# A change to a kernel

A Trainium2 kernel in raw Bass. Each change is traced through the code before it is run; then its result is given, and at the end why.

## The inputs

From the reference program:

~~~python
D_MODEL = 2048
BATCH = 1
SEQ = 256
DEPTH = 1
MEM_LEN = 256
EPS = 1e-6
NEG_INF = -1e30
ROPE_THETA = 500000.0
Q_BLOCK = 128
DA_HEADS = 8
DA_DK = 64
DA_DV = 2 * DA_DK
NSA_HEADS = 16
NSA_GROUPS = 4
NSA_HPG = NSA_HEADS // NSA_GROUPS
NSA_DK = 64
CMP_LEN = 32
CMP_STRIDE = 16
CMP_HIDDEN = 128
SEL_LEN = 64
SEL_TOPK = 16
WINDOW = 512
FORCE_BONUS = 100.0
ROPE_DIM = DA_DK // 4
X_HEADS = 4
X_DH = 128
PEER_HEADS = 8
PEER_NKEYS = 128
PEER_EXPERTS = PEER_NKEYS * PEER_NKEYS
PEER_DQ = 256
PEER_TOPK = 16
PEER_CHUNK = 128
SPLIT_SIZES = (DA_HEADS * 2 * DA_DK, DA_HEADS * 2 * DA_DK, DA_HEADS * DA_DV,
               NSA_HEADS * NSA_DK, 6 * NSA_GROUPS * NSA_DK, NSA_HEADS * 3, 2 * D_MODEL)
IN_COLS = sum(SPLIT_SIZES)
SPLIT_POINTS = [int(o) for o in np.cumsum(SPLIT_SIZES)[:-1]]
kernel_name = 'hybrid_diffattn_nsa_peer_block'
~~~

The reference program's inputs, by name, type and shape:

~~~text
x: float32 [1, 256, 2048]
mem: float32 [1, 256, 2048]
positions: int32 [1, 256]
norm_mix_g: float32 [1, 2048]
w_in: float32 [1, 2048, 9776]
da_lambda_q1: float32 [1, 64]
da_lambda_k1: float32 [1, 64]
da_lambda_q2: float32 [1, 64]
da_lambda_k2: float32 [1, 64]
da_subln_g: float32 [1, 128]
nsa_cmp_pos: float32 [1, 32, 64]
nsa_cmpk_w1: float32 [1, 2048, 128]
nsa_cmpk_w2: float32 [1, 128, 64]
nsa_cmpv_w1: float32 [1, 2048, 128]
nsa_cmpv_w2: float32 [1, 128, 64]
w_branch_da: float32 [1, 1024, 2048]
w_branch_nsa: float32 [1, 1024, 2048]
w_out: float32 [1, 2048, 2048]
norm_x_g: float32 [1, 2048]
norm_mem_g: float32 [1, 2048]
w_xq: float32 [1, 2048, 512]
w_xkv: float32 [1, 2048, 1024]
w_xo: float32 [1, 512, 2048]
norm_ffn_g: float32 [1, 2048]
peer_wq: float32 [1, 2048, 2048]
peer_keys1: float32 [1, 128, 128]
peer_keys2: float32 [1, 128, 128]
peer_u: float32 [1, 16384, 2048]
peer_v: float32 [1, 16384, 2048]
norm_final_g: float32 [2048]
~~~

## The kernel

This version passes the check below. Parts that the changes do not touch are left out, as marked.

~~~python
import math
from contextlib import ExitStack
import numpy as np
import concourse.bass as bass
from concourse import mybir
F32 = mybir.dt.float32
U32 = mybir.dt.uint32
I32 = mybir.dt.int32
F32R = mybir.dt.float32r
ALU = mybir.AluOpType
ACT = mybir.ActivationFunctionType
AX = mybir.AxisListType
P = 128
D = 2048
S = 256
C = S // P
KT = D // P
NW = 512
PIECES = 8
KS = KT // PIECES
# ... lines 21 to 29 left out
NG_COLS = N_H * 3
# ... lines 31 to 38 left out
X_H, X_DH = 4, 128
X_SCALE = X_DH ** -0.5
PH, PK, NKEYS = 8, 16, 128
UNITS = PH * C
HW = 2 * NKEYS
HK = KS * NW // HW
HP = PIECES // 2
T_KV, T_QKV, T_NG, T_BG, T_BR, T_WO, T_XQ, T_XO, T_PQ = 0, 2, 13, 14, 22, 26, 30, 31, 32
N_TILES = 36
N_QKV, N_BG, N_BR, N_WO, N_PQ = 11, 8, 4, 4, 4
A_PQ = T_XO
H_MEM, H_X, H_OT, H_MIX, H_X2, H_OX, H_X3 = 0, 8, 16, 24, 32, 40, 42
# ... lines 51 to 59 stand in the diff
LAG = 2
# ... lines 61 to 66 stand in the diff
def raw_slot(g):
    if g < 2 * HP:
        return 11 + g
    return g if g < 11 else (g - 11) % 8
# ... lines 71 to 84 left out
        self.eng, self.sem, self.n, self.var, self.per = eng, sem, 0, None, 0
# ... lines 86 to 95 left out
def block_program(nc, x, mem, positions, norm_mix_g, w_in, lq1, lk1, lq2, lk2, subln_g, cmp_pos, ck1, ck2,
# ... lines 97 to 99 left out
    with ctx:
        def sb(name, shape, dt=F32):
            return ctx.enter_context(nc.sbuf_tensor(name, shape, dt))
        def sem(name):
            return ctx.enter_context(nc.semaphore(name))
# ... lines 105 to 127 left out
        xn3 = xn3_t[:, :, :]
# ... lines 129 to 143 left out
        later = big[:, 4 * D:4 * D + 6144]
        xf = big[:, 7 * D:9 * D].rearrange("p (k s) -> p k s", k=KT)
# ... lines 146 to 156 left out
        kT = arena[:, 1024:1280]
        Sc, Pr, at = ([m[:, f:f + 1024].rearrange("p (b n) -> p b n", b=2) for m in (arena, later)] for f in (1536, 2560, 3584))
        dqk = arena[:, 4608:5120].rearrange("p (c t n) -> p c t n", c=C, t=2)
        nqs = arena[:, 5120:5632].rearrange("p (c t k d) -> p c t k d", c=C, t=2, k=2)
        kks = arena[:, 1280:1536].rearrange("p (c k d) -> p c k d", c=C, k=2)
        pcT = arena[0:N_CMP, 5632:6144].rearrange("p (t s) -> p t s", t=2)
        qxT = later[:, 0:1024].rearrange("p (h s) -> p h s", h=X_H)
        oxT = later[:, 1024:2048].rearrange("p (h s) -> p h s", h=X_H)
        ox = later[:, 4608:5632].rearrange("p (c n) -> p c n", c=C)
        raw_pieces = [wq[:, s, :, :] for s in range(8)] + [later[:, f:f + KS * NW].rearrange("p (k n) -> p k n", k=KS) for f in (2048, 3072, 5120)] + [wb[:, s, :, :] for s in range(8)]
        scores = later[:, 0:UNITS * 256]
        qpT = later[:, 4096:5120].rearrange("p (j s) -> p j s", j=4)
        half_mix = big[:, 2048:2560]
        vmem = sb("vmem", [P, C, NW])
        kxT = sb("kxT", [P, X_H, S])
# ... lines 172 to 198 left out
        sums = sb("sums", [P, 6, 4])
        rec = sb("rec", [P, 8])
# ... lines 201 to 209 left out
        kxT_flat = kxT[:, :, :].rearrange("p h s -> p (h s)")
        wk = vmem_flat[:, 0:256].rearrange("p (t n) -> p t n", t=2)
        wk2 = vmem_flat[:, 256:512]
        top = sb("top", [P, 2, PK])
        topi = sb("topi", [P, 2, PK], U32)
        topf = sb("topf", [P, 2, PK])
        cand = vmem_flat[:, 512:768].rearrange("p (a b) -> p a b", a=PK)
        sc16 = sb("sc16", [P, PK])
        ci = sb("ci", [P, PK], U32)
# ... lines 219 to 234 left out
        B = [psum[:, n * NW:(n + 1) * NW] for n in range(8)]
# ... lines 236 to 251 left out
        tp_ready = [sem(f"tp_ready{b}") for b in range(2)]
        tp_free = [sem(f"tp_free{b}") for b in range(2)]
        consts_ready, sq_done, ms_done, rstd_done, xn_done = map(sem, ("consts_ready", "sq_done", "ms_done", "rstd_done", "xn_done"))
        dve_steps, act_steps, pool_steps = map(sem, ("dve_steps", "act_steps", "pool_steps"))
        angle_ready, sin_done, rope_done = map(sem, ("angle_ready", "sin_done", "rope_done"))
        lam_in, lam_exp = sem("lam_in"), sem("lam_exp")
        cmp_staged, blk_ready, hid_ready, hid_done, cmp_ready, cmp_done = map(sem, ("cmp_staged", "blk_ready", "hid_ready", "hid_done", "cmp_ready", "cmp_done"))
        staged, sc_ready, sc_free, nm_ready, exp_done = map(sem, ("staged", "sc_ready", "sc_free", "nm_ready", "exp_done"))
        da_ready, pt_ready, at_ready, pv_ready, ev_done = map(sem, ("da_ready", "pt_ready", "at_ready", "pv_ready", "ev_done"))
        dT_ready, dT_free, nqT_ready, nqT_free, kT_ready, kT_free, cs_ready, cs_free, pcT_ready, pcT_free = map(sem, (
            "dT_ready", "dT_free", "nqT_ready", "nqT_free", "kT_ready", "kT_free", "cs_ready", "cs_free", "pcT_ready", "pcT_free"))
        cm_ready, cexp_done, cp_ready = map(sem, ("cm_ready", "cexp_done", "cp_ready"))
        subln_sq, subln_ms, subln_rstd, subln_done, mix_ready, h_done = map(sem, ("subln_sq", "subln_ms", "subln_rstd", "subln_done", "mix_ready", "h_done"))
        idx_ready, idx_v_ready = map(sem, ("idx_ready", "idx_v_ready"))
        pool_turns, pe_turns, dve_turns = map(sem, ("pool_turns", "pe_turns", "dve_turns"))
        u_landed = [sem(f"u_landed{r}") for r in range(RING)]
        v_landed = [sem(f"v_landed{r}") for r in range(RING)]
        dot_done, v_used, route_scores, route_exp, gelu_done, ga_ready, diag_ready, vacc_free, y_done = map(
# ... lines 270 to 276 stand in the diff
        def last_slot(j):
            return (v_ring, u_ring)[j % 2][:, j % (2 * RING) // 2, :]
        def last_landed(eng, j):
            r, turn = j % (2 * RING) // 2, j // (2 * RING) + 1
# ... lines 281 to 288 left out
        def head_wide(piece):
            return piece.rearrange("p k n -> p (k n)").rearrange("p (k n) -> p k n", k=HK)
# ... lines 291 to 296 left out
        def _(sp):
# ... lines 298 to 350 left out
            def raw_piece(g):
                s = raw_slot(g)
                if g < 2 * HP:
                    src = pq_heads[g % HP][:, :, g // HP * HW:(g // HP + 1) * HW]
                    dst = head_wide(raw_pieces[s])
                else:
                    tile, n = 1 + (g - 2 * HP) // PIECES, g % PIECES
                    src = pq[n][:, :, tile * NW:(tile + 1) * NW]
                    dst = raw_pieces[s]
                sp.dma_start(dst, src).then_inc(wq_landed[s], 16)
            for n in range(PIECES):
                load(n, T_XQ, xq[n])
            sp.wait_ge(w_used, T_XQ * PIECES + WR)
            for g in range(HP):
                raw_piece(g)
            for i in range(WR):
                sp.wait_ge(w_split, T_XQ * PIECES + WR + i + 1 + WR)
                xo_piece(i)
            for i in range(WR, PIECES):
                sp.wait_ge(w_used, T_XQ * PIECES + WR + (i - WR) // 2 + 1 + WR)
                xo_piece(i)
            sp.wait_ge(w_used, T_XO * PIECES + WR)
            sp.dma_start(grow, norm_ffn_g[0].partition_broadcast(P)).then_inc(grow_landed, 16)
            for g in range(HP, 2 * HP):
                raw_piece(g)
# ... lines 376 to 383 stand in the diff
                    sp.wait_ge(xo_done, X_H + (g - 11) // 2 + 1)
                else:
                    sp.wait_ge(wq_used, g - 7)
                raw_piece(g)
            sp.wait_ge(wq_used, RAWS)
            sp.dma_start(gfin[:, :], norm_final_g.partition_broadcast(P)).then_inc(gfin_landed, 16)
            sp.wait_ge(y_done, 1)
            last_landed(sp, PK - 2)
            sp.dma_start(out_v[:, 0, :], xn3[:, 0, :]).then_inc(out_landed, 16)
            for n in range(2):
                for q, ready, count in ((n, y_act, n + 1), (n + 2, y_done, n + 2)):
                    sp.wait_ge(ready, count)
                    sp.dma_start(out_v[:, 1, q * NW:(q + 1) * NW], xn3[:, 1, q * NW:(q + 1) * NW]).then_inc(out_landed, 16)
            sp.wait_ge(out_landed, 16 * 5)
        @block.gpsimd
        def _(pool):
# ... lines 400 to 463 left out
            def fetch_u(u, j, par):
                r = j % RING
                pool.wait_ge(dot_done, u * 16 + (j + 1))
                if not isinstance(u, int):
                    pool.sem_inc(pool_turns, 1)
                nc.gpsimd.indirect_dma_start(u_ring[:, r, :], None, peer_u[0],
                                             bass.IndirectOffsetOnAxis(ap=idx_u[par][:, j:j + 1], axis=0)).then_inc(u_landed[r], 16)
# ... lines 471 to 482 left out
            def fetch_last(j):
# ... lines 484 to 490 left out
                nc.gpsimd.indirect_dma_start(last_slot(j), None, peer_v[0],
                                             bass.IndirectOffsetOnAxis(ap=idx_v[1][:, j:j + 1], axis=0)
                                             ).then_inc((v_landed, u_landed)[j % 2][k % RING], 16)
            def both_rows(u, par, more=True):
                for j in range(PK):
# ... lines 496 to 501 left out
                    else:
                        if j + U_LEAD == PK:
                            pool.wait_ge(v_used, UNITS * 16 + (RING - 32))
# ... lines 505 to 507 left out
            def step(u, par, more=True):
                pool.wait_ge(v_used, u * 16 + (RING - 32))
                pool.sem_inc(pool_turns, 1)
                keep_indices(u - 1, 1 - par)
                both_rows(u, par, more)
            pool.wait_ge(idx_first, 1)
# ... lines 514 to 539 stand in the diff
                if j % 2 == 0:
                    if ahead == PK:
                        pool.wait_ge(idx_ready, 4)
                    fetch_u(2 + ahead // PK, ahead % PK, ahead // PK)
                    ahead += 1
# ... lines 545 to 557 left out
        def _(pe):
            def tp_begin(n):
                pe.wait_ge(tp_free[n % 2], n // 2 + 1)
                return B[2 + n % 2]
            def evacuated(n):
                pe.wait_ge(tp_free[n % 2], n // 2 + 2)
# ... lines 564 to 568 left out
            def transposes(n, tiles):
                bank = tp_begin(n)
                pe.sem_inc(pe_turns, 1)
                transpose_all(bank, tiles).then_inc(tp_ready[n % 2], 1)
            def part(tile, acc, n, lhs, bank=0, first=0, final=PIECES - 1, cols=NW):
                pe.wait_ge(w_split, tile * PIECES + (n + 1 + WR))
                for c in range(C):
                    if n == first:
                        pe.wait_ge((acc_free if bank == 0 else nacc_free)[c], acc + 1)
                    for k in range(KS):
                        hi, lo = (lhs[:, t, (n - first) * KS + k, c * P:(c + 1) * P] for t in range(2))
                        w_h, w_l = (ws[:, n % WR, t, k, 0:cols] for t in range(2))
                        dst = B[bank + c][:, 0:cols]
# ... lines 582 to 632 left out
            for n in range(PIECES):
# ... lines 634 to 636 left out
                for k in range(KS):
                    kk = n * KS + k
                    w_h, w_l = (ws[:, n % WR, t, k, 0:NG_COLS] for t in range(2))
                    dst = B[0][0:NG_COLS, 0:S]
# ... lines 641 to 684 left out
            with pe.Fori(0, N_G) as g:
                for j in range(2):
                    step = g * 2 + j
                    U = [g * 12 + (6 * j + u) for u in range(6)]
# ... lines 689 to 831 left out
            def qx_transposes(c):
                pe.wait_ge(act_steps, 5 + 2 * c)
# ... lines 834 to 845 left out
            def XS(v):
                c, hp = v // 2, v % 2
                for m in range(2):
                    last = nc.tensor.matmul(B[X_BANKS[v]][:, m * S:(m + 1) * S], qxT[:, 2 * hp + m, c * P:(c + 1) * P],
                                            kxT[:, 2 * hp + m, :], start=True, stop=True)
                last.then_inc(sc_ready, 1)
            def XT(v):
                probs_T(48 + v, v, 4, exp_done, 48 + v + 1 + LAG, 1)
            def XV(v):
                hp, a, bank = v % 2, at[1][:, v % 2, :], B[5 if v == 1 else 7]
                values(48 + v, [(bank[:, m * P:(m + 1) * P],
                                 [(a[:, (2 * m + kc) * P:(2 * m + kc + 1) * P], vmem[:, kc, (2 * hp + m) * P:(2 * hp + m + 1) * P]) for kc in range(2)])
# ... lines 858 to 880 stand in the diff
                                            start=(k == 0), stop=(k == X_H - 1))
                    if k == X_H - 1:
# ... lines 883 to 893 stand in the diff
                    kk = n * HK + k
                    last = nc.tensor.matmul(B[c][:, 0:HW], xf[:, kk, c * P:(c + 1) * P], head_wide(raw_pieces[raw_slot(n)])[:, k, :],
                                            start=(kk == 0), stop=(kk == KT - 1))
                if c == 1:
                    last.then_inc(wq_used, 1)
                elif n == HP - 1:
                    last.then_inc(acc0_ready, 1)
            def h0_transposes(c):
                pe.wait_ge(act_steps, 8 + c)
                transposes(G_H0T[c], [(stage_b[:, c, t * P:(t + 1) * P], t * P) for t in range(2)])
            def h0_scores(c):
                evacuated(G_H0T[c])
                bank = tp_begin(G_H0S[c])
# ... lines 907 to 924 stand in the diff
            def h1_scores():
                evacuated(G_H1T)
                bank = tp_begin(G_H1S)
                for c in range(C):
                    for half in range(2):
                        last = nc.tensor.matmul(bank[:, (2 * c + half) * P:(2 * c + half + 1) * P],
                                                qpT[:, 2 + half, c * P:(c + 1) * P], keysT[:, half, :],
                                                start=True, stop=True)
                last.then_inc(tp_ready[1], 1)
            def raw_tile_piece(i, n):
                g = 2 * HP + (i - 1) * PIECES + n
                pe.wait_ge(wq_landed[raw_slot(g)], 16 * raw_turn(g))
                if n == 0 and i == 1:
                    pe.wait_ge(act_steps, 9)
                for c in range(C):
                    if n == 0 and i > 1:
                        pe.wait_ge(acc_free[c], i + A_PQ + 1)
                    for k in range(KS):
                        last = nc.tensor.matmul(B[c], xf[:, n * KS + k, c * P:(c + 1) * P], raw_pieces[raw_slot(g)][:, k, :],
                                                start=(n == 0 and k == 0), stop=(n == PIECES - 1 and k == KS - 1))
                    if c == C - 1:
                        last.then_inc(wq_used, 1)
                    elif n == PIECES - 1:
                        last.then_inc(acc0_ready, 1)
# ... lines 949 to 954 left out
            def tile_scores(i):
                for c in range(C):
                    pe.wait_ge(tp_free[c], i * 2 + GQ // 2 + 2)
                for hh in range(2):
# ... lines 959 to 963 left out
                    last.then_inc(tp_ready[hh], 1)
            def v_slot(u, c, j, first=False, final=False):
                r = j % RING
                pe.wait_ge(v_landed[r], u * 64 + 16 * (j // RING + 1))
# ... lines 968 to 976 left out
            pe.wait_ge(sc_free, 48 + LAG)
            for c in range(C):
                pe.wait_ge(nacc_free[c], 1 + N_BR)
# ... lines 980 to 1024 stand in the diff
            for i in range(1, N_PQ):
                for n in range(2 if i == 1 else 0, PIECES):
                    raw_tile_piece(i, n)
# ... lines 1028 to 1038 left out
            for c in range(C):
                pe.wait_ge(acc_free[c], A_PQ + N_PQ + 1)
                pe.wait_ge(tp_free[c], (GQ + 14) // 2 + 2)
# ... lines 1042 to 1054 left out
        def _(act):
            A = nc.scalar.activation
# ... lines 1057 to 1083 left out
            def four(n):
                return B[2 + n % 2].rearrange("p (t s) -> p t s", t=4)
# ... lines 1086 to 1097 left out
            def evac(n, dst, src):
                act.wait_ge(tp_ready[n % 2], n // 2 + 1)
                A(dst, src, ACT.Copy).then_inc(tp_free[n % 2], 1)
# ... lines 1101 to 1172 left out
            def x_exps(v):
                act.wait_ge(nm_ready, 48 + v + 1)
                act.wait_ge(pt_ready, 48 + v + 1)
                for m in range(2):
                    last = A(Pr[1][:, v % 2, m * S:(m + 1) * S], B[X_BANKS[v]][:, m * S:(m + 1) * S], ACT.Exp,
                             scale=X_SCALE, bias=x_nmx[:, v, m:m + 1], accum_out=sums[:, v, 1 + m:2 + m])
                last.then_inc(exp_done, 1)
            def copy_pt(U, u, nt, x=0):
                act.wait_ge(pt_ready, U + 1 + LAG)
                act.wait_ge(pv_ready, U + 1)
                A(at[x][:, u % 2, 0:nt * P], B[6][:, 0:nt * P], ACT.Copy).then_inc(at_ready, 1)
            with act.Fori(0, N_G) as g:
                for j in range(2):
                    step = g * 2 + j
                    U = [g * 12 + (6 * j + u) for u in range(6)]
# ... lines 1188 to 1266 left out
            def x_query(c):
                copy_acc(c, T_XQ, T_XQ, stage_b[:, c, :], 2)
                act.wait_ge(acc_free[c], T_XQ + 2)
                act.sem_inc(act_steps, 2)
# ... lines 1271 to 1279 stand in the diff
                A(stage_b[:, c, :], h[:, c, q * NW:(q + 1) * NW], ACT.Square, accum_out=h_ssq[:, c, q:q + 1]).then_inc(h_sq, 1)
                act.wait_ge(h_sq, 4 * c + q + 1)
            x_query(0)
            x_query_T(0)
            x_exps(0), x_exps(1)
            x_query(1)
# ... lines 1286 to 1302 stand in the diff
                        act.wait_ge(acc0_ready, i + (A_PQ + 1))
                    else:
                        act.wait_ge(wq_used, i * PIECES + 2 * HP)
                    A(stage_b[:, c, :], B[c], ACT.Copy, scale=rstd[:, 6 + c:7 + c]).then_inc(acc_free[c], 1)
                    act.wait_ge(acc_free[c], i + (A_PQ + 2))
                    act.sem_inc(act_steps, 1)
                for c in range(C):
                    act.wait_ge(tp_ready[c], i * 2 + (GQ // 2 + 1))
                    A(qpT[:, :, c * P:(c + 1) * P], four(c), ACT.Copy).then_inc(tp_free[c], 1)
                for hh in range(2):
                    act.wait_ge(tp_ready[hh], i * 2 + (GQ // 2 + 2))
                    A(scores[:, bass.ds(i * 1024 + 512 * hh, 512)] if not isinstance(i, int) else scores[:, i * 1024 + 512 * hh:i * 1024 + 512 * hh + 512],
                      B[2 + hh], ACT.Copy).then_inc(tp_free[hh], 1)
            def route_softmax(u):
                act.wait_ge(route_scores, u + 1)
                A(ex[:, :], sc16[:, :], ACT.Exp, bias=nsc[:, :], accum_out=exs[:, 0:1]).then_inc(route_exp, 1)
            def h0_query(c):
                if c == 0:
                    act.wait_ge(acc0_ready, A_PQ + 1)
                else:
                    act.wait_ge(wq_used, HP)
# ... lines 1324 to 1341 stand in the diff
            for c in range(C):
                act.wait_ge(acc_free[c], A_PQ + 2)
            act.sem_inc(act_steps, 1)
            evac(G_H1T, qpT[:, 2:4, :], B[2].rearrange("p (t s) -> p t s", t=2))
            evac(G_H1S, scores[:, 2 * HW:4 * HW], B[3])
            route_softmax(1)
            query_tile(1)
            def gelu(par, u):
                act.wait_ge(dot_done, u * 16 + (16 + RING))
                A(act_u[:, :], dots[:, par, :], ACT.Gelu, scale=rstd[:, 6 + par:7 + par]).then_inc(gelu_done, 1)
            def diagonals(par, u, js):
                for j in js:
# ... lines 1354 to 1361 stand in the diff
            gelu(1, 1)
            diagonals(0, 0, range(RING, 12))
            route_softmax(3)
# ... lines 1365 to 1379 left out
            def last_diagonals(ps):
                for p in ps:
                    act.wait_ge(v_used, (UNITS - 1) * 16 + (p + 1))
                    A(diag[:, p % RING, :], ident[:, :], ACT.Copy, scale=ga[:, 1, 2 * p:2 * p + 1]).then_inc(diag_ready, 1)
# ... lines 1384 to 1396 left out
        def _(dve):
# ... lines 1398 to 1562 left out
            with dve.Fori(0, N_G) as g:
                link.loop(g, ATT_STEPS)
                for j in range(2):
                    step = g * 2 + j
                    U = [g * 12 + (6 * j + u) for u in range(6)]
# ... lines 1568 to 1704 left out
            def XEV(v):
                c, hp, bank = v // 2, v % 2, B[5 if v == 1 else 7]
                dve.wait_ge(pv_ready, 48 + v + 1 + LAG)
                link(V.reciprocal(rec[:, 2 * v:2 * v + 2], sums[:, v, 1:3]))
                V.tensor_tensor(ox[:, c, 256 * hp:256 * hp + 256].rearrange("p (m d) -> p m d", m=2), bank[:, 0:256].rearrange("p (m d) -> p m d", m=2),
                                rec[:, 2 * v:2 * v + 2].unsqueeze(2).broadcast_to([P, 2, P]), ALU.mult).then_inc(ev_done, 1)
            def x_probs_T(v):
                dve.wait_ge(pt_ready, 48 + v + 1 + LAG)
                dve.wait_ge(pv_ready, 48 + v + 1)
                V.tensor_copy(at[1][:, v % 2, :], B[6]).then_inc(at_ready, 1)
            def XMX(v):
                dve.wait_ge(sc_ready, 48 + v + 1 + LAG)
                link(V.reduce_max(x_max[:, v, :], B[X_BANKS[v]].rearrange("p (m n) -> p m n", m=2), axis=AX.X))
                V.tensor_scalar(x_nmx[:, v, :], x_max[:, v, :], -X_SCALE, None, ALU.mult).then_inc(nm_ready, 1)
            def xo_out(p):
# ... lines 1720 to 1726 stand in the diff
            def mean_h(c):
                dve.wait_ge(h_sq, 4 * c + 3)
                link(V.reduce_sum(h_msq[:, c, 0:1], h_ssq[:, c, 0:3], axis=AX.X))
                link(V.tensor_scalar(h_msq[:, c, 1:2], h_msq[:, c, 0:1], 1.0 / D, EPS, ALU.mult, ALU.add))
                dve.wait_ge(h_sq, 4 * c + 4)
                V.scalar_tensor_tensor(out=msq[:, 6 + c:7 + c], in0=h_ssq[:, c, 3:4], scalar=1.0 / D, in1=h_msq[:, c, 1:2],
                                       op0=ALU.mult, op1=ALU.add).then_inc(ms_done, 1)
            def best8(src, vals, ids):
                dve.sem_inc(dve_turns, 1)
                link(V.max(vals[:, 0:8], src))
                dve.sem_inc(dve_turns, 1)
            def next8(src, scratch, vals, ids):
                link(V.match_replace(scratch, vals[:, 0:8], src, -3.0e38))
                dve.sem_inc(dve_turns, 1)
                link(V.max(vals[:, 8:16], scratch))
                dve.sem_inc(dve_turns, 1)
                link(V.max_index(ids[:, 8:16], vals[:, 8:16], scratch))
            def candidates():
                halves = [(wk[:, t, :], wk2[:, t * P:(t + 1) * P], top[:, t, :], topi[:, t, :]) for t in range(2)]
                dve.sem_inc(dve_turns, 1)
                for src, scratch, vals, ids in halves:
                    last = V.max(vals[:, 0:8], src)
                link(last)
                dve.sem_inc(dve_turns, 1)
                for src, scratch, vals, ids in halves:
                    V.max_index(ids[:, 0:8], vals[:, 0:8], src)
                for src, scratch, vals, ids in halves:
                    last = V.match_replace(scratch, vals[:, 0:8], src, -3.0e38)
                link(last)
                dve.sem_inc(dve_turns, 1)
                for src, scratch, vals, ids in halves:
                    last = V.max(vals[:, 8:16], scratch)
                link(last)
                dve.sem_inc(dve_turns, 1)
                for src, scratch, vals, ids in halves:
                    last = V.max_index(ids[:, 8:16], vals[:, 8:16], scratch)
                link(last)
                V.tensor_copy(topf[:, :, :], topi[:, :, :])
                link(V.tensor_tensor(cand[:, :, :], top[:, 0, :].unsqueeze(2).broadcast_to([P, PK, PK]),
                                     top[:, 1, :].unsqueeze(1).broadcast_to([P, PK, PK]), ALU.add))
            cand_flat = cand[:, :, :].rearrange("p a b -> p (a b)")
            def decode(u, par, cols, ready):
                n = cols.stop - cols.start
                V.tensor_scalar(ab[:, 0, cols], ci[:, cols], 4, None, ALU.logical_shift_right)
                link(V.tensor_scalar(ab[:, 1, cols], ci[:, cols], PK - 1, None, ALU.bitwise_and))
                link(V.tensor_copy(abf[:, :, cols], ab[:, :, cols]))
                for t in range(2):
                    last = V.tensor_tensor(onehot[:, t, cols, :], abf[:, t, cols].unsqueeze(2).broadcast_to([P, n, PK]),
                                           iota16[:, :].unsqueeze(1).broadcast_to([P, n, PK]), ALU.is_equal)
# ... lines 1776 to 1788 left out
                V.scalar_tensor_tensor(out=idx_u[par][:, cols], in0=e12[:, 0, cols], scalar=float(NKEYS), in1=e12[:, 1, cols],
                                       op0=ALU.mult, op1=ALU.add).then_inc(ready, 1)
            def max_score():
                V.tensor_scalar(nsc[:, :], sc16[:, 0:1], -1.0, None, ALU.mult).then_inc(route_scores, 1)
            def route_keys(src):
                link(V.tensor_copy(wk[:, :, :].rearrange("p t n -> p (t n)"), src))
                candidates()
            def route_pairs(u, par):
                dve.wait_ge(route_exp, u)
                best8(cand_flat, sc16, ci)
                V.max_index(ci[:, 0:8], sc16[:, 0:8], cand_flat)
                next8(cand_flat, wk2[:, :], sc16, ci)
# ... lines 1801 to 1809 stand in the diff
                decode(0, 0, slice(0, 8), idx_first)
            def first_route_rest():
                next8(cand_flat, wk2[:, :], sc16, ci)
                max_score()
                decode(0, 0, slice(8, PK), idx_ready)
            def route_weights(u, par):
                dve.wait_ge(route_exp, u + 1)
                link(V.reciprocal(exs[:, 1:2], exs[:, 0:1]))
                link(V.tensor_scalar(gw[:, par, :], ex[:, :], exs[:, 1:2], None, ALU.mult))
            XMX(0), XMX(1)
# ... lines 1820 to 1836 stand in the diff
                dve.wait_ge(dot_done, u * 16 + (j + RING))
                V.scalar_tensor_tensor(out=product, in0=u_ring[:, r, :], scalar=1.0, in1=xn3[:, par, :], op0=ALU.mult, op1=ALU.mult,
# ... lines 1839 to 1842 left out
                    dve.wait_ge(diag_ready, u * 16 - 16)
                V.tensor_tensor(ga[:, par, :], act_u[:, :], gw[:, par, :], ALU.mult).then_inc(ga_ready, 1)
# ... lines 1845 to 1854 stand in the diff
                if j == 12:
                    route_weights(1, 1)
            def step(u, par, route_next, weigh_last=True):
                for j in range(PK):
                    dot(u, par, j)
                    if route_next and j == 3:
                        route_keys(scores[:, bass.ds(u * 256 + 256, 256)] if not isinstance(u, int) else scores[:, u * 256 + 256:u * 256 + 512])
                    if route_next and j == 5:
# ... lines 1863 to 1869 stand in the diff
            dve.wait_ge(tp_free[1], G_H1S // 2 + 2)
            step(1, 1, True, False)
            step(2, 0, True, False)
            weigh(2, 0)
            for hh in range(2):
                dve.wait_ge(tp_free[hh], (GQ + 14) // 2 + 2)
# ... lines 1876 to 1954 left out
~~~

## The check

Each version is built for the chip and then run in the instruction-level simulator with its race detector on. The run must end, and the outputs must be finite and agree with the reference within bounds. A version can fail by a data race, a semaphore race, a deadlock, NaN or inf, wrong values, a read of memory that it has not written, or a refusal by the build. The simulator fills memory that was never written with NaN and refuses most reads of bytes that still belong to an earlier tile.

## Change 1, to the kernel above

~~~diff
--- before.py
+++ after.py
@@ -51,9 +51,9 @@
 N_MEM, N_X, N_X2, N_X3 = 0, 8, 16, 24
 G_MEM, G_POS, G_KEYS, G_MK, G_X, G_CMP, G_NG, G_ATT = 0, 8, 9, 10, 12, 20, 24, 26
 G_OT = G_ATT
-G_MIX, G_X2, G_QX, G_OX, G_X3 = (G_OT + n for n in (8, 16, 24, 26, 28))
-G_H0T, G_H0S = (G_X3 + 4, G_X3 + 10), (G_X3 + 5, G_X3 + 11)
-G_H1T, G_H1S = G_X3 + 12, G_X3 + 13
+G_MIX, G_X2, G_QX = (G_OT + n for n in (8, 16, 24))
+G_OX, G_X3, G_H0T, G_H0S = ((G_QX + n, G_QX + m) for n, m in ((2, 9), (3, 10), (7, 14), (8, 15)))
+G_H1T, G_H1S = G_QX + 16, G_QX + 17
 GQ = G_H1S + 1 - 4
 T_CMP = T_QKV + K_CMP // NW
 ATT_STEPS, ROUTE_STEPS = 56, 17
@@ -61,6 +61,7 @@
 RING = 4
 S_BANK = (4, 2)
 X_BANKS = (4, 5, 0, 1)
+XO_BANK = (4, 5, 4, 5, 6, 7, 1, 0)
 U_LEAD = 4
 QR = 19
 RAWS = 2 * HP + (N_PQ - 1) * PIECES
@@ -270,7 +271,7 @@
             sem, ("dot_done", "v_used", "route_scores", "route_exp", "gelu_done", "ga_ready", "diag_ready", "vacc_free", "y_done"))
         wq_landed = [sem(f"wq_landed{r}") for r in range(QR)]
         wq_used = sem("wq_used")
-        xo_done, xo_free, h_sq, idx_first = sem("xo_done"), sem("xo_free"), sem("h_sq"), sem("idx_first")
+        xo_done, xo_free, h_sq, idx_first, rec_ready = map(sem, ("xo_done", "xo_free", "h_sq", "idx_first", "rec_ready"))
         h_last = sem("h_last")
         y_act, pre_done = sem("y_act"), sem("pre_done")
         v_added, last_sq, last_ms, last_rstd = map(sem, ("v_added", "last_sq", "last_ms", "last_rstd"))
@@ -376,8 +377,8 @@
             sp.wait_ge(ev_done, 48 + X_H + 1)
             for g in range(2 * HP, 2 * HP + 2):
                 raw_piece(g)
-            for b in range(2):
-                sp.wait_ge(tp_ready[b], (G_OX + b) // 2 + 1)
+            for n in G_OX:
+                sp.wait_ge(tp_ready[n % 2], n // 2 + 1)
             raw_piece(2 * HP + 2)
             for g in range(11, RAWS):
                 if g < 19:
@@ -514,26 +515,28 @@
             for j in range(RING):
                 fetch_u(0, j, 0)
             rsqrt(3, 1)
+            for j in range(RING, 8):
+                fetch_u(0, j, 0)
             pool.wait_ge(idx_ready, 1)
             keep_indices(0, 0)
-            for j in range(RING, 10):
+            for j in range(8, 12):
                 fetch_u(0, j, 0)
             pool.wait_ge(wq_used, 2 * HP)
             for j in range(RING):
                 fetch_v(0, j, 0)
-            for j in range(10, PK):
+            for j in range(12, PK):
                 fetch_u(0, j, 0)
             pool.wait_ge(idx_ready, 2)
             keep_indices(1, 1)
             for j in range(PK):
                 fetch_u(1, j, 1)
             pool.wait_ge(idx_ready, 3)
-            for j in range(U_LEAD):
+            for j in range(2 * RING):
                 fetch_u(2, j, 0)
-            ahead = U_LEAD
+            ahead = 2 * RING
             for j in range(RING, PK):
                 fetch_v(0, j, 0)
-                if (j - RING) % 3 != 2:
+                if j % 3 == 0:
                     fetch_u(2, ahead, 0)
                     ahead += 1
             for j in range(PK):
@@ -858,23 +861,27 @@
                                 for m in range(2)], evs=48 if v == 1 else None)
             def ox_transposes(c):
                 pe.wait_ge(ev_done, 48 + 2 * c + 2 + 1)
-                transposes(G_OX + c, [(ox[:, c, t * P:(t + 1) * P], t * P) for t in range(X_H)])
+                transposes(G_OX[c], [(ox[:, c, t * P:(t + 1) * P], t * P) for t in range(X_H)])
             def xo_pass(p, ks=range(X_H)):
                 c, n = p // X_H, p % X_H
-                dst = B[4 + p % 2 if c == 0 else p]
+                dst = B[XO_BANK[p]]
                 for k in ks:
                     piece = 2 * n + k // KS
                     if k == 0:
                         if n == 0:
-                            evacuated(G_OX + c)
+                            evacuated(G_OX[c])
                         if p == 1:
                             pe.wait_ge(ev_done, 48 + 2 + 1)
-                        elif 2 <= p < 6:
+                        elif p in (2, 3):
                             pe.wait_ge(xo_free, p - 1)
+                        elif p == 4:
+                            pe.wait_ge(at_ready, 48 + X_H + 1)
+                        elif p == 5:
+                            pe.wait_ge(ev_done, 48 + X_H + 1)
                         elif p == 6:
-                            pe.wait_ge(at_ready, 48 + X_H + 1)
+                            pe.wait_ge(exp_done, 48 + X_H + LAG)
                         elif p == 7:
-                            pe.wait_ge(ev_done, 48 + X_H + 1)
+                            pe.wait_ge(act_steps, 8)
                     if c == 0 and k % KS == 0:
                         pe.wait_ge(wq_landed[piece], 16)
                     last = nc.tensor.matmul(dst, oxT[:, k, c * P:(c + 1) * P], raw_pieces[piece][:, k % KS, :],
@@ -883,11 +890,11 @@
                         last.then_inc(xo_done, 1)
             def x3_transposes(q, c):
                 pe.wait_ge(xn_done, N_X3 + 4 * c + q + 1)
-                transposes(G_X3 + 6 * c + q, [(xn3[:, c, (4 * q + t) * P:(4 * q + t + 1) * P], t * P) for t in range(4)])
+                transposes(G_X3[c] + q, [(xn3[:, c, (4 * q + t) * P:(4 * q + t + 1) * P], t * P) for t in range(4)])
             def h0_piece(n, c):
                 if c == 0:
                     pe.wait_ge(wq_landed[raw_slot(n)], 16)
-                evacuated(G_X3 + 6 * c + n)
+                evacuated(G_X3[c] + n)
                 if n == 0:
                     pe.wait_ge(exp_done, 48 + X_H + LAG)
                 for k in range(HK):
@@ -907,18 +914,19 @@
                 for half in range(2):
                     last = nc.tensor.matmul(bank[:, half * P:(half + 1) * P], qpT[:, half, c * P:(c + 1) * P], keysT[:, half, :],
                                             start=True, stop=True)
-                last.then_inc(tp_ready[1], 1)
-            def h1_piece(n):
+                last.then_inc(tp_ready[G_H0S[c] % 2], 1)
+            def h1_piece(n, c):
                 g = HP + n
-                pe.wait_ge(wq_landed[raw_slot(g)], 16)
+                if c == 0:
+                    pe.wait_ge(wq_landed[raw_slot(g)], 16)
                 if n == 0:
-                    pe.wait_ge(xo_free, 6)
-                for c in range(C):
-                    for k in range(HK):
-                        kk = n * HK + k
-                        last = nc.tensor.matmul(B[4 + c][:, 0:HW], xf[:, kk, c * P:(c + 1) * P], head_wide(raw_pieces[raw_slot(g)])[:, k, :],
-                                                start=(kk == 0), stop=(kk == KT - 1))
-                last.then_inc(wq_used, 1)
+                    pe.wait_ge(xo_free, 3 + c)
+                for k in range(HK):
+                    kk = n * HK + k
+                    last = nc.tensor.matmul(B[4 + c][:, 0:HW], xf[:, kk, c * P:(c + 1) * P], head_wide(raw_pieces[raw_slot(g)])[:, k, :],
+                                            start=(kk == 0), stop=(kk == KT - 1))
+                if c == 1:
+                    last.then_inc(wq_used, 1)
             def h1_transposes():
                 pe.wait_ge(act_steps, 10)
                 transposes(G_H1T, [(stage_b[:, c, HW + t * P:HW + (t + 1) * P], (2 * t + c) * P) for t in range(2) for c in range(C)])
@@ -980,45 +988,45 @@
             evacuated(G_QX)
             XS(0), XS(1)
             xq_piece(WR + 3, 1)
-            XT(0)
+            XT(0), XT(1), XV(0)
             qx_transposes(1)
-            XT(1), XV(0), XV(1)
+            XV(1)
             evacuated(G_QX + 1)
             for c in range(C):
                 pe.wait_ge(acc_free[c], T_XQ + 2)
-            XS(2), XS(3)
+            XS(2)
             ox_transposes(0)
-            xo_pass(0)
-            XT(2)
-            xo_pass(1, range(0, 2))
-            XT(3), XV(2)
-            xo_pass(1, range(2, 4))
-            XV(3)
+            XS(3)
+            xo_pass(0), xo_pass(1)
             x3_transposes(0, 0)
             xo_pass(2)
-            ox_transposes(1)
             x3_transposes(1, 0)
             xo_pass(3)
             x3_transposes(2, 0)
             h0_piece(0, 0), h0_piece(1, 0)
             x3_transposes(3, 0)
             h0_piece(2, 0), h0_piece(3, 0)
-            xo_pass(4, range(0, 1))
+            XT(2)
             h0_transposes(0)
-            xo_pass(4, range(1, 2))
+            XT(3)
             h0_scores(0)
-            xo_pass(4, range(2, 4)), xo_pass(5), xo_pass(6)
-            x3_transposes(0, 1)
-            xo_pass(7)
-            x3_transposes(1, 1)
-            x3_transposes(2, 1)
+            XV(2)
+            h1_piece(0, 0)
+            XV(3)
+            h1_piece(1, 0)
+            ox_transposes(1)
+            h1_piece(2, 0)
+            xo_pass(4), xo_pass(5), xo_pass(6), xo_pass(7)
+            for q in range(3):
+                x3_transposes(q, 1)
+            h1_piece(3, 0)
             h0_piece(0, 1), h0_piece(1, 1)
             x3_transposes(3, 1)
-            h0_piece(2, 1), h0_piece(3, 1), h1_piece(0)
+            h0_piece(2, 1), h0_piece(3, 1), h1_piece(0, 1), h1_piece(1, 1)
             h0_transposes(1)
-            h1_piece(1)
+            h1_piece(2, 1)
             h0_scores(1)
-            h1_piece(2), h1_piece(3), raw_tile_piece(1, 0)
+            h1_piece(3, 1), raw_tile_piece(1, 0)
             h1_transposes()
             raw_tile_piece(1, 1)
             h1_scores()
@@ -1271,9 +1279,9 @@
             def x_query_T(c):
                 evac(G_QX + c, qxT[:, :, c * P:(c + 1) * P], four(c))
             def ox_T(c):
-                evac(G_OX + c, oxT[:, :, c * P:(c + 1) * P], four(G_OX + c))
+                evac(G_OX[c], oxT[:, :, c * P:(c + 1) * P], four(G_OX[c]))
             def x3_T(q, c):
-                n = G_X3 + 6 * c + q
+                n = G_X3[c] + q
                 evac(n, xf[:, 4 * q:4 * q + 4, c * P:(c + 1) * P], four(n))
             def h_square(q, c):
                 act.wait_ge(h_done, 2 * N_WO + 4 * c + q + 1)
@@ -1286,17 +1294,14 @@
             x_query_T(1)
             ox_T(0)
             x_exps(2), x_exps(3)
-            copy_pt(50, 2, 4, 1)
-            copy_pt(51, 3, 4, 1)
             x3_T(0, 0)
             h_square(0, 0)
-            ox_T(1)
             x3_T(1, 0)
             h_square(1, 0)
             x3_T(2, 0)
             h_square(2, 0)
+            h_square(3, 0)
             x3_T(3, 0)
-            h_square(3, 0)
             def query_tile(i):
                 for c in range(C):
                     if c == 0:
@@ -1324,18 +1329,28 @@
                 act.wait_ge(rstd_done, norm_count(3, c))
                 A(stage_b[:, c, 0:HW], B[c][:, 0:HW], ACT.Copy, scale=rstd[:, 6 + c:7 + c]).then_inc(act_steps, 1)
             def h0_T(c):
-                evac(G_H0T[c], qpT[:, 0:2, c * P:(c + 1) * P], B[2][:, 0:2 * P].rearrange("p (t s) -> p t s", t=2))
+                evac(G_H0T[c], qpT[:, 0:2, c * P:(c + 1) * P], B[2 + G_H0T[c] % 2][:, 0:2 * P].rearrange("p (t s) -> p t s", t=2))
+            def x_out(v):
+                act.wait_ge(pv_ready, 48 + v + 1 + LAG)
+                act.wait_ge(rec_ready, v - 1)
+                for m in range(2):
+                    last = A(ox[:, 1, (2 * (v % 2) + m) * P:(2 * (v % 2) + m + 1) * P], B[7][:, m * P:(m + 1) * P], ACT.Copy,
+                             scale=rec[:, 2 * v + m:2 * v + m + 1])
+                last.then_inc(ev_done, 1)
             h0_query(0)
             h0_T(0)
+            x_out(2), x_out(3)
+            ox_T(1)
+            for q in range(3):
+                h_square(q, 1)
             for q in range(3):
                 x3_T(q, 1)
-                h_square(q, 1)
+            h_square(3, 1)
             x3_T(3, 1)
-            h_square(3, 1)
             route_softmax(0)
             h0_query(1)
             h0_T(1)
-            evac(G_H0S[1], scores[:, 256:512], B[3][:, 0:256])
+            evac(G_H0S[1], scores[:, 256:512], B[2 + G_H0S[1] % 2][:, 0:256])
             act.wait_ge(wq_used, 2 * HP)
             for c in range(C):
                 A(stage_b[:, c, HW:2 * HW], B[4 + c][:, 0:HW], ACT.Copy, scale=rstd[:, 6 + c:7 + c]).then_inc(acc_free[c], 1)
@@ -1354,8 +1369,8 @@
                     act.wait_ge(v_used, u * 16 + (j + 1))
                     A(diag[:, j % RING, :], ident[:, :], ACT.Copy, scale=ga[:, par, j:j + 1]).then_inc(diag_ready, 1)
             gelu(0, 0)
+            query_tile(2)
             route_softmax(2)
-            query_tile(2)
             act.wait_ge(ga_ready, 1)
             diagonals(0, 0, range(0, RING))
             query_tile(N_PQ - 1)
@@ -1720,7 +1735,7 @@
                 c, n = p // X_H, p % X_H
                 dve.wait_ge(xo_done, p + 1)
                 cols = slice(n * NW, (n + 1) * NW)
-                V.tensor_tensor(h[:, c, cols], B[4 + p % 2 if c == 0 else p], h[:, c, cols], ALU.add).then_inc(xo_free, 1)
+                V.tensor_tensor(h[:, c, cols], B[XO_BANK[p]], h[:, c, cols], ALU.add).then_inc(xo_free, 1)
                 dve.wait_ge(xo_free, p + 1)
                 dve.sem_inc(h_done, 1)
                 V.tensor_tensor(xn3[:, c, cols], h[:, c, cols], grow[:, cols], ALU.mult).then_inc(xn_done, 1)
@@ -1801,9 +1816,9 @@
                 max_score()
                 decode(u, par, slice(0, PK), idx_ready)
             def first_route():
-                dve.wait_ge(tp_ready[1], G_H0S[0] // 2 + 1)
-                link(V.tensor_copy(wk[:, :, :].rearrange("p t n -> p (t n)"), B[3][:, 0:256]))
-                dve.sem_inc(tp_free[1], 1)
+                dve.wait_ge(tp_ready[G_H0S[0] % 2], G_H0S[0] // 2 + 1)
+                link(V.tensor_copy(wk[:, :, :].rearrange("p t n -> p (t n)"), B[2 + G_H0S[0] % 2][:, 0:256]))
+                dve.sem_inc(tp_free[G_H0S[0] % 2], 1)
                 candidates()
                 best8(cand_flat, sc16, ci)
                 link(V.max_index(ci[:, 0:8], sc16[:, 0:8], cand_flat))
@@ -1820,17 +1835,16 @@
             x_probs_T(0), x_probs_T(1)
             XEV(0), XEV(1), XMX(2), XMX(3)
             dve.wait_ge(grow_landed, 16)
-            xo_out(0)
-            XEV(2)
-            xo_out(1)
-            XEV(3)
-            xo_out(2), xo_out(3)
+            for p in range(X_H):
+                xo_out(p)
+            for v in (2, 3):
+                dve.wait_ge(exp_done, 48 + v + 1 + LAG)
+                V.reciprocal(rec[:, 2 * v:2 * v + 2], sums[:, v, 1:3]).then_inc(rec_ready, 1)
             mean_h(0)
+            x_probs_T(2), x_probs_T(3)
             first_route()
             for p in range(X_H, 2 * X_H):
                 xo_out(p)
-            mean_h(1)
-            first_route_rest()
             def dot(u, par, j):
                 r = j % RING
                 dve.wait_ge(u_landed[r], u * 64 + 16 * (j // RING + 1))
@@ -1845,10 +1859,14 @@
             dve.wait_ge(w_used, T_XO * PIECES + WR)
             for j in range(PK):
                 dot(0, 0, j)
+                if j == 0:
+                    mean_h(1)
                 if j == 1:
+                    first_route_rest()
+                if j == 3:
                     route_weights(0, 0)
                 if j == 7:
-                    dve.wait_ge(tp_free[1], G_H0S[1] // 2 + 2)
+                    dve.wait_ge(tp_free[G_H0S[1] % 2], G_H0S[1] // 2 + 2)
                     route_keys(scores[:, 256:512])
                 if j == 9:
                     route_pairs(1, 1)
@@ -1863,7 +1881,7 @@
                         route_pairs(u + 1, 1 - par)
                     if not weigh_last and j == 7:
                         weigh(u - 1, 1 - par)
-                    if route_next and j == 9:
+                    if route_next and j == (9 if weigh_last else 13):
                         route_weights(u + 1, 1 - par)
                 if weigh_last:
                     weigh(u, par)
~~~

### Trace

1. Hunks in diff order.
- Group numbers: G_OX, G_X3 become per-c pairs, and G_H0T, G_H0S take new numbers for c=0; these choose B[2]/B[3] and the tp_ready/tp_free counts.
- XO_BANK moves the eight output-projection passes to banks 4,5,4,5,6,7,1,0.
- New semaphore rec_ready.
- SP: the wait on the OX transposes follows the new pair.
- Pool: order of fetch_u/fetch_v, with 8 early rows from idx_first.
- PE helpers: xo_pass waits, h0_scores parity, h1_piece split by c with xo_free 3+c.
- PE order: XT(2), XT(3), XV(2), XV(3) move behind x3/h0 work of half 0.
- ACT: copy_pt(50/51) dropped; x_out(2), x_out(3) added; squares reordered; query_tile(2) before route_softmax(2).
- DVE: XO_BANK reads, B[2] for first_route, x_probs_T(2/3) added, XEV(2/3) replaced by reciprocals, mean_h(1) and first_route_rest moved into the dot loop, route_weights position.

2. Numbering. G_OT=26, so G_QX=50; G_OX=(52,59), G_X3=(53,60), G_H0T=(57,64), G_H0S=(58,65), G_H1T=66, G_H1S=67, GQ=64 as before. PE issues 50, 51, 52, 53..56, 57, 58, 59, 60..63, 64, 65, 66, 67, without a gap. Group 58 is on B[2]; `first_route` waits tp_ready[0] >= 30 and raises tp_free[0]; group 60 wants tp_free[0] >= 31, which follows from that increment. Group 59 wants tp_free[1] >= 30, given by `h0_T(0)`. The counts are consistent.

3. Do the new banks collide? p=2 on B4 waits xo_free 1, p=3 on B5 waits xo_free 2. p=4 on B6 waits at_ready 53, the value that formerly protected B6. p=5 on B7 waits ev_done 53, reached by `x_out(3)`. p=6 on B1 waits exp_done 54, after `x_exps(3)`. p=7 on B0 waits act_steps 8, after `h0_query(0)` read B0. Then h0_piece(0,1) overwrites B1: `x3_transposes(2, 1)` before it waits xn_done 24+4+2+1=31, incremented after xo_out(6) read B1. B0 is rewritten by raw tile 1 after `x3_transposes(3, 1)` waited xn_done 32. No bank conflict here.

4. h1_piece: B4 opens after xo_free >= 3 (xo_out(2) read B4) and B5 after xo_free >= 4 (xo_out(3) read B5). Each bank has one accumulation group, with start only at kk==0. wq_used rises only at c==1, so g=0..3 gives 4 and g=4..7 gives 8; ACT's `wq_used, 2 * HP` still implies that both halves are complete. Sound.

5. x_out legality: ScalarE reads PSUM B7 with a [P,1] SBUF scale and writes fp32 SBUF. rec is signalled: `rec_ready, v - 1` is 1 for v=2 and 2 for v=3. The reciprocal waits exp_done 51 and 52, hence v+1+LAG = 53, 54 for the two (48+3+2=53, 48+4+2=54), so sums is written. Closed.

6. Deadlock? PE XT(3) wants at_ready from x_probs_T(2), which comes after mean_h(0); that wants the four squares of half 0, which ACT issues before h0_query(0). x_probs_T(3) wants pv_ready 52, that is XV(1). first_route wants group 58, behind XT(3). ACT route_softmax(0) waits max_score, now after dot 1; dots 0..3 need rows fetched off idx_first. Pool rsqrt(3,1) wants mean_h(1), after dot 0. fetch_u(0,4..7) uses index columns 4..7 and those columns are from `slice(0, 8)`. No cycle appears.

7. The moved attention steps now overlap half 0's query in time. Do their SBUF bytes overlap? In `later`, from `for f in (1536, 2560, 3584)`: Pr[1] is 2560:3584, and at[1] is 3584:4608, with b=0 at 3584:4096 and b=1 at 4096:4608. ox c=0 is 4608:5120, c=1 is 5120:5632. `qpT = later[:, 4096:5120]` with j=4, s=256: j=0 is 4096:4352, j=1 is 4352:4608. So qpT[:, 0:2, :] is exactly at[1][:, 1, :]. Tile v=3 uses b = 3 % 2 = 1.

8. Who accesses 4096:4608, and in what order? ACT `h0_T(0)` writes qpT[:, 0:2, 0:128], columns 4096:4224 and 4352:4480. PE `h0_scores(0)` reads those same columns. DVE `x_probs_T(3)` writes all of 4096:4608 with `V.tensor_copy(at[1][:, v % 2, :], B[6])`, and PE XV(3) reads them. Before the change XT(3), XV(2), XV(3) preceded h0_transposes(0) on PE, so the last at read was done before h0_T(0) wrote.

9. New PE order: XT(2), h0_transposes(0), XT(3), h0_scores(0), XV(2), h1_piece(0,0), XV(3). x_probs_T(3) waits only pt_ready >= 54 (XT(3)) and pv_ready >= 52 (XV(1)). XT(3) stands after h0_transposes(0) but before h0_scores(0), and PE has made no `evacuated(57)` wait at that point. Hence neither ACT's h0_T(0) write nor PE's h0_scores(0) read is ordered before the DVE write.

10. Could the reverse order be enforced, DVE first? h0_T(0) waits tp_ready[1] for group 57 only, which fires before XT(3); h0_scores waits for ACT's tp_free and tp_begin(58). Neither waits at_ready. The at_ready consumer of tile 3 is XV(3), later still. So the pair is unordered both ways. Any order also damages data: DVE before ACT leaves query values inside the probabilities XV(3) reads; ACT before DVE risks h0_scores(0) reading probabilities; even if the scores are read first, the detector still sees no edge. The bodies of `probs_T` and `values` are left out, but the printed arguments name only exp_done, and a wait inside XT(3) on ACT's h0_T evacuation is not shown. The Trainium skill's overview states that engines are parallel and synchronise only through semaphores, so nothing implicit orders ACT, DVE and PE here.

11. Remaining places. SP slot 9 (3072:4096) covers at[1] b=0 and waits ev_done 53, after XV(3): safe. Slot 10 (5120:6144) overlaps ox c=1 and waits both G_OX transposes: safe. `h1_transposes` writes to qpT 2:4 overlap ox c=0, long transposed. The reordering of query_tile(2) and route_softmax(2) shows no cycle in printed lines.

12. Weighing: banks, counts and waits close everywhere examined. The one open pair is columns 4096:4608 of `later`, written by ACT as qpT and by DVE as at[1] b=1, with PE readers of both, in the same window and without an edge. It is met on every schedule, well before any output comparison. Forecast: a data race reported at x_probs_T(3) against h0_T(0) or h0_scores(0).

Verdict before the run: it fails with a data race (chance of passing: 6 in 100).

### Result

The version failed with a data race.

~~~text
RaceCondition: Single-core race (core 0)
WRITE(big_58) without proper synchronization with prior op READ(big_58) which is PE instruction #3773, but this WRITE is only synchronized with PE instructions through #3772.
Prior Instruction I-4309 :  PE Matmult wait:S[tp_free0]>=30 out=[dt.float32@banks_set+1024:[[4096, 128], [1, 128]]] in=[dt.float32@keysT_set:[[256, 128], [1, 128]], dt.float32@big_58_set+12288:[[19456, 128], [1, 128]]] start_tensor_calc=True stop_tensor_calc=True tile_size=(128, 128) tile_position=(0, 0) 
Current Instruction I-8092 : DVE TensorCopy wait:S[pv_ready]>=52 out=[dt.float32@big_58_set+12288:[[19456, 128], [1, 512]]] in=[dt.float32@banks_set+3072:[[4096, 128], [1, 512]]]  update:S[at_ready]++1
~~~

## Trying a fix

Trace step 9 found it: PE #3773 is `h0_scores(0)`, reading `qpT` at 8192+4096=12288; the DVE copy is `x_probs_T(3)`. Scoring must precede `XT(3)`. Likely the same slip: `wk`, `wk2` and `cand` overlay `vmem` (`vmem_flat`'s definition is left out), so with these buffers `first_route` must await `XV(3)`.

~~~diff
--- before.py
+++ after.py
@@ -1009,6 +1009,6 @@
             XT(2)
             h0_transposes(0)
+            h0_scores(0)
             XT(3)
-            h0_scores(0)
             XV(2)
             h1_piece(0, 0)
@@ -1817,4 +1817,5 @@
                 decode(u, par, slice(0, PK), idx_ready)
             def first_route():
+                dve.wait_ge(pv_ready, 48 + X_H + LAG)
                 dve.wait_ge(tp_ready[G_H0S[0] % 2], G_H0S[0] // 2 + 1)
                 link(V.tensor_copy(wk[:, :, :].rearrange("p t n -> p (t n)"), B[2 + G_H0S[0] % 2][:, 0:256]))
~~~

`x_probs_T(3)` waits for `XT(3)`, which now follows `h0_scores(0)` and through `evacuated(57)` also `h0_T(0)`. The new wait for 54 on `pv_ready` puts the routing writes after `XV(3)`. No cycle is visible: `XV(3)` needs only `x_probs_T(3)`, landed weights and `x_out(2)`, none behind `first_route`. The left-out helpers, and a further hidden fault in the reordered routing or fetches, remain the risk. Chance of passing: 80 in 100.

The patched version passed the check.

The run confirms that the patched version passes in the simulator; it was not run on a chip. The patch cures the overlap but gives up `XT(3)` ahead of `h0_scores(0)` and `first_route` alongside the last value matmuls. That `wk` overlays `vmem` was a guess at a left-out line, and no run tested that wait alone. "needs only" is false: `h1_piece(0, 0)`, ahead of `XV(3)`, also waits on `xo_free`. "Scoring must precede `XT(3)`" is too strong: a wait in `x_probs_T(3)` for `tp_ready[0]` at 30, before its copy, would order that copy too. That form was not run.

## Why change 1 failed

The rule is the Trainium skill's overview: engines synchronise only through semaphores, so a second use of shared columns needs an edge from the last reader of the first. Before the change, PE order gave that edge: `XV(3)` stood ahead of `h0_transposes(0)` and `h0_scores(0)`, hence of `h0_T(0)` and `first_route`. The change put `XT(3)` between `h0_transposes(0)` and `h0_scores(0)`, and the copy in `x_probs_T(3)` waits for no PE work later than `XT(3)`. A chip could be harmed: queries could overwrite probabilities, or probabilities queries. The damage was not run on a chip.

The trace in hindsight. The forecast was right; steps 7 to 9 decided it. Step 5 is false in "waits exp_done 51 and 52": `48 + v + 1 + LAG` gives 53 and 54. Step 10 is false in "Any order also damages data": if `h0_T(0)`, then `h0_scores(0)`, then the copy run in turn, both readers get their data, and the patched version enforces that order. Step 11 is loose in "`h1_transposes` writes to qpT 2:4": the PE helper writes a PSUM bank, and ACT's `evac(G_H1T, qpT[:, 2:4, :], ...)` writes `qpT`. Step 12's "The one open pair" likely misses a second: `first_route` writing `wk`, `wk2` and `cand`, parts of `vmem_flat`, against `XV(2)` and `XV(3)` reading `vmem`; no message named it. Step 10 leans on the left-out bodies of `probs_T` and `values`; the message settles that no hidden wait ordered the scores read.

To carry over. When work is moved past another phase, expand every alias of the shared buffers that either of them reads or writes, here `at`/`qpT` and probably `vmem`/`wk`, and check that semaphores, together with the order on an engine where that counts, order each new overlap. Do not stop at the first overlap found.
